# A change to a kernel

A Trainium2 kernel in raw Bass. Each change is traced through the code before it is run; then its result is given, and at the end why.

## The inputs

From the reference program:

~~~python
D_MODEL = 1024
BATCH = 1
SEQ = 1024
DEPTH = 1
N_HEADS_ATTN = 8
N_KV_GROUPS = 2
HEADS_PER_GROUP = N_HEADS_ATTN // N_KV_GROUPS
HEAD_DIM = 64
ATTN_WIDTH = N_HEADS_ATTN * HEAD_DIM
KV_WIDTH = N_KV_GROUPS * HEAD_DIM
CMP_BLOCK = 32
CMP_STRIDE = 16
CMP_HIDDEN = 2 * HEAD_DIM
SEL_BLOCK = 64
N_SEL = 16
WINDOW = 512
SEL_QCHUNK = 32
WIN_QBLOCK = 128
ROPE_THETA = 10000.0
FORCE_SCORE = 1.0e4
MASK_VALUE = -1.0e30
SSM_WIDTH = 256
SSM_GROUP = 16
SSM_GROUPS = SSM_WIDTH // SSM_GROUP
SSM_STATE = 64
DT_MIN = 0.001
DT_MAX = 0.1
NORM_EPS = 1e-6
N_BRANCHES = 2
IN_SPLITS = (ATTN_WIDTH, 6 * KV_WIDTH, 3 * N_HEADS_ATTN, ATTN_WIDTH,
             SSM_WIDTH, SSM_WIDTH, N_BRANCHES * D_MODEL)
IN_WIDTH = sum(IN_SPLITS)
IN_OFFSETS = tuple(int(v) for v in np.cumsum(IN_SPLITS)[:-1])
kernel_name = "hybrid_nsa_s5_gated_block"
~~~

The reference program's inputs, by name, type and shape:

~~~text
x: float32 [1, 1024, 1024]
c: float32 [1, 1024]
w_ada: float32 [1, 1024, 3072]
b_ada: float32 [1, 3072]
norm_gain: float32 [1, 1024]
w_in: float32 [1, 1024, 4376]
pe_cmp_k: float32 [1, 32, 64]
w_cmp_k1: float32 [1, 2048, 128]
b_cmp_k1: float32 [1, 128]
w_cmp_k2: float32 [1, 128, 64]
pe_cmp_v: float32 [1, 32, 64]
w_cmp_v1: float32 [1, 2048, 128]
b_cmp_v1: float32 [1, 128]
w_cmp_v2: float32 [1, 128, 64]
lam_re: float32 [1, 16, 64]
lam_im: float32 [1, 16, 64]
log_dt: float32 [1, 16]
b_re: float32 [1, 16, 64, 16]
b_im: float32 [1, 16, 64, 16]
c_re: float32 [1, 16, 16, 64]
c_im: float32 [1, 16, 16, 64]
d_skip: float32 [1, 256]
w_glu: float32 [1, 256, 512]
w_proj_attn: float32 [1, 512, 1024]
w_proj_ssm: float32 [1, 256, 1024]
w_out: float32 [1, 1024, 1024]
final_gain: float32 [1024]
~~~

## The kernel

This version passes the check below. Parts that the changes do not touch are left out, as marked.

~~~python
import math
import numpy as np
import concourse.bass as bass
from concourse import mybir
P = 128
SEQ = 1024
D_MODEL = 1024
KT = D_MODEL // P
ST = SEQ // P
HALF = 512
NC_HALF = SEQ // HALF
HEADS, GROUPS, HD = 8, 2, 64
HPG = HEADS // GROUPS
CMP_BLOCK, CMP_STRIDE = 32, 16
NCMP = (SEQ - CMP_BLOCK) // CMP_STRIDE + 1
PAIRS = CMP_BLOCK // 2
CMP_HIDDEN = 2 * HD
WIN_TILES = 512 // P
EPS = 1e-6
MASK = -1.0e30
MAX_FLOOR = -1.0e29
TINY = 1.0e-30
SG, SC, SS = 16, 16, 64
SW = SG * SC
SSM_T = SG // 2
CH = 8
NCH = SEQ // CH
IN_W = 4376
COL_Q, COL_KV, COL_GATE, COL_U, COL_ZS, COL_MA, COL_MS = 0, 512, 1280, 1816, 2072, 2328, 3352
NGATE = 3 * HEADS
ROUND = 1.5 * 2.0 ** 23
TWO_PI_1, TWO_PI_2, TWO_PI_3 = 6.28125, 0.0019350051879882812, 3.019915981956753e-07
SIN_2PI = 6.2831845
VW = HD + 2
PROWS = 56
CHUNKS = [(COL_U, 256), (COL_ZS, 256), (COL_Q, 256), (COL_Q + 256, 256), (COL_KV, 256),
          (COL_GATE, 280), (COL_GATE + 280, 256), (COL_KV + 256, 256), (COL_KV + 512, 256)]
U_, ZS_, Q0_, Q1_, KC_, Z0_, Z1_, KS_, KW_ = range(9)
CW = 280
R_H = 16544
R_K = R_H + 65536
R_V = R_K + 32768
R_Q = R_V + 8448
R_Z = R_Q + 16384
R_O = R_Z + 16384
R_W = R_O + 8192
R_C = R_W + 5 * CW * 4 * KT
# ... lines 48 to 69 left out
    def __init__(self, eng, sem):
        self.eng, self.sem, self.n = eng, sem, 0
    def mark(self, ins):
        self.n += 1
        ins.then_inc(self.sem, 1)
    def wait(self):
        self.eng.wait_ge(self.sem, self.n)
    def link(self, ins):
        self.mark(ins)
        self.wait()
# ... lines 80 to 94 left out
LAG = 3
# ... lines 96 to 126 left out
        parts = [[("ND", n, 0), ("ND", n, 1)] for n in norm]
# ... lines 128 to 140 left out
def build(nc, x, c, w_ada, b_ada, norm_gain, w_in, pe_cmp_k, w_cmp_k1, b_cmp_k1, w_cmp_k2,
# ... lines 142 to 144 left out
    F, R, B = mybir.dt.float32, mybir.dt.float32r, mybir.dt.bfloat16
    ALU, ACT, AX = mybir.AluOpType, mybir.ActivationFunctionType, mybir.AxisListType
    def at(name, shape, dt, offset):
        return nc.alloc_sbuf_tensor_at(name, shape, dt, offset=offset)
    def f(ap):
        return ap.bitcast(F)
    ada = at("ada", [P, KT, 2048], F, R_H)
    ht_hi = at("ht_hi", [P, KT, SEQ], R, R_H)
    ht_lo = at("ht_lo", [P, KT, SEQ], R, R_H + 32768)
    xs = at("xs", [P, ST, D_MODEL], F, R_K)
    xt = at("xt", [P, KT, SEQ], F, R_Q)
# ... lines 156 to 163 left out
    whi = [at(f"whi{s}", [P, KT, CW], R, R_W + KT * CW * 4 * (1 + s)) for s in range(2)]
    wlo = [at(f"wlo{s}", [P, KT, CW], R, R_W + KT * CW * 4 * (3 + s)) for s in range(2)]
# ... lines 166 to 168 left out
    def const(name, shape, dt, size=4):
        n = size * int(np.prod(shape[1:]))
        t = at(name, shape, dt, top[0])
        top[0] += (n + 31) // 32 * 32
        return t
# ... lines 174 to 193 left out
    modc = const("modc", [P, 2 * KT], F)
    g1 = const("g1", [P, KT], F)
# ... lines 196 to 219 left out
    gt = [at(f"gt{r}", [P, SSM_T, P], F, R_K + 9216 + 4096 * r) for r in range(2)]
    toep = at("toep", [P, SG, P], F, R_K + 17408)
    b_r = at("b_r", [P, SSM_T, NCH], F, R_K + 25600)
    gs = [at(f"gs{r}", [P, SSM_T, CH, SC], F, R_K + 17408 + 4096 * r) for r in range(2)]
    klag = at("klag", [SC, SG, CH * SC], F, R_Z)
    b_i = at("b_i", [P, SSM_T, NCH], F, R_Z)
    zi = at("zi", [P, SSM_T, NCH], F, R_Z + 4096)
    zr = at("zr", [P, SSM_T, NCH], F, R_K + 9216)
    utok = at("utok", [P, SG, CH, SC], F, R_Q)
    ut = at("ut", [P, SG, NCH], F, R_Z + 8192)
    ecos = at("ecos", [P, SSM_T, NCH], F, R_V)
    esin = at("esin", [P, SSM_T, NCH], F, R_V + 4096)
    etmp = at("etmp", [P, SSM_T, NCH], F, R_Q + 8192)
    etmp2 = at("etmp2", [P, SSM_T, NCH], F, R_Q + 12288)
    ytok = at("ytok", [P, CH, SW], F, R_V)
    yt = at("yt", [P, 2, SEQ], F, R_Z)
# ... lines 236 to 252 left out
    NPT = 4
# ... lines 254 to 259 left out
    NW = 12
# ... lines 261 to 284 left out
    bank = [nc.alloc_psum_tensor(f"bank{i}", [P, HALF], F) for i in range(2)]
    slc_max = nc.alloc_psum_tensor("slc_max", [P, SEQ], F)
    win_max = nc.alloc_psum_tensor("win_max", [P, SEQ], F)
    bank += [slc_max[:, 0:HALF], slc_max[:, HALF:SEQ], win_max[:, 0:HALF], win_max[:, HALF:SEQ]]
    bank += [nc.alloc_psum_tensor(f"bank{i}", [P, HALF], F) for i in (6, 7)]
    bank = [b[:, :] for b in bank]
    def max_no(h, i):
        return ST * h + i
    def other_max(h, i):
        return slc_max if h == 0 and i % 2 else win_max
    names = {}
    def sem(name):
        names[name] = nc.alloc_semaphore(name)
        return names[name]
    units, plan, b7_after = attention_plan()
    NU = len(units)
# ... lines 301 to 307 left out
    s_xtr, s_mod = sem("s_xtr"), sem("s_mod")
    s_h32, s_hhi, s_hlo = sem("s_h32"), sem("s_hhi"), sem("s_hlo")
    s_whi, s_wlo = sem("s_whi"), sem("s_wlo")
    s_unit = sem("s_unit")
    s_evd, s_eva = sem("s_evd"), sem("s_eva")
    s_tr, s_trf = sem("s_tr"), sem("s_trf")
    s_ch_d, s_ch_a, s_ch_p = sem("s_ch_d"), sem("s_ch_a"), sem("s_ch_p")
    s_masks = sem("s_masks")
    s_one = {}
    def once(name):
        if name not in s_one:
            s_one[name] = sem("s_" + name)
        return s_one[name]
    unit_list = [(w, i) for w in range(9) for i in range(4 if w == ZS_ else ST)]
    unit_no = {u: n for n, u in enumerate(unit_list)}
    reads_d = {U_: False, ZS_: False, Q0_: True, Q1_: True, KC_: True, Z0_: True, Z1_: False,
               KS_: True, KW_: True}
    reads_a = {U_: True, ZS_: True, Q0_: False, Q1_: False, KC_: True, Z0_: True, Z1_: True,
               KS_: False, KW_: False}
    def read_count(table, n):
        return sum(1 for w, _ in unit_list[:n] if table[w])
    def unit_bank(n):
        w, i = unit_list[n]
        if w == U_:
            return bank[i // 2][:, (i % 2) * 256:(i % 2) * 256 + 256]
        return bank[4 + (n - ST) % 4]
    FILLS = (["gt"] * 4 + ["klag"] * 4 + ["ut"] * 4 + ["bu"] * 4 + ["y"] * 4 + ["yt"] * 4
             + ["kc"] * 8 + ["ks"] * 8 + ["q"] * 2 + ["kw"] * 8)
    EARLY = ST + 2
    first = {}
    for n, name in enumerate(FILLS):
        first.setdefault(name, n)
    def key_fill(m):
        return first["ks"] + m if m < ST else first["kw"] + m - ST
    C_RE, C_IM = c_re[0], c_im[0]
    with nc.Block() as block:
        @block.sync
        def _(sp):
            def load_ada(k):
                sp.dma_start(ada[:, k, :], w_ada[0, P * k:P * k + P, 0:2048]).then_inc(s_blk[k], 16)
            def load_x(i):
                sp.dma_start(xs[:, i, :], x[0, P * i:P * i + P, :]).then_inc(s_x[i], 16)
            w_view = w_in[0].rearrange("(k p) n -> p k n", p=P)
            def load_w(w):
                c0, n = CHUNKS[w]
                sp.dma_start(wraw[:, :, 0:n], w_view[:, :, c0:c0 + n]).then_inc(s_raw, 16)
# ... lines 354 to 365 left out
            sp.dma_start(aug[:, :], t_aug).then_inc(s_small, 16)
            for w in range(len(CHUNKS)):
                if w >= 1:
                    sp.wait_ge(s_whi, w)
                    sp.wait_ge(s_wlo, w)
                    load_w(w)
                if w == Q1_:
                    sp.wait_ge(once("lags"), 1)
                    for i in range(CH):
                        sp.dma_start(toep[SC * i:SC * i + SC, :, SC * i:CH * SC], klag[:, :, 0:(CH - i) * SC])\
                          .then_inc(once("toep"), 16)
                    sp.wait_ge(s_tr, first["bu"] + 4)
                    sp.dma_start(wglu[:, :, :], w_glu[0].rearrange("(k p) n -> p k n", p=P))\
                      .then_inc(once("wglu"), 16)
                if w == Z1_:
                    sp.wait_ge(once("gluo"), 4)
                    for r, (a, b, pe) in enumerate(((w_cmp_k1, w_cmp_k2, pe_cmp_k),
                                                    (w_cmp_v1, w_cmp_v2, pe_cmp_v))):
                        sp.dma_start(w1[r][:, :, :], a[0].rearrange("(m p) n -> p m n", p=P))\
                          .then_inc(once("cmpw"), 16)
                    sp.wait_ge(s_tr, first["kc"] + 8)
                    for r, (b, pe, b1) in enumerate(((w_cmp_k2, pe_cmp_k, b_cmp_k1),
                                                     (w_cmp_v2, pe_cmp_v, b_cmp_v1))):
                        sp.dma_start(w2[r][:, :], b[0]).then_inc(once("cmpw"), 16)
                        sp.dma_start(pec[r][:, :], pe[0].rearrange("(m l) d -> (l d) m", l=2),
                                     allow_slow_non_contiguous=True).then_inc(once("cmpw"), 16)
                        sp.dma_start(b1c[r][:, :], b1[0].rearrange("(p a) -> p a", a=1),
                                     allow_slow_non_contiguous=True).then_inc(once("cmpw"), 16)
            def slot_parts(n):
                nb, kind = divmod(n, 2)
                gate = COL_MA if kind == 0 else COL_MS
                proj = w_proj_attn if kind == 0 else w_proj_ssm
                kp = 4 if kind == 0 else 2
                return nb, gate, proj, kp
# ... lines 400 to 436 left out
        def _(pool):
            ch = Chain(pool, s_ch_p)
            def tt(o, a, b, op):
                return nc.gpsimd.tensor_tensor(o, a, b, op)
            nc.gpsimd.memset(onesq[:, :], 1.0).then_inc(once("vc0"), 1)
            nc.gpsimd.memset(f(vchi[:, :, :]), 0.0).then_inc(once("vc0"), 1)
            nc.gpsimd.memset(f(vclo[:, :, :]), 0.0).then_inc(once("vc0"), 1)
            sl = dict(allow_slow_non_contiguous=True)
            pool.dma_start(ramp[:, :], t_ramp.to_broadcast([P, 160])).then_inc(s_ssmp, 16)
            for gp in range(2):
                half = slice(SS * gp, SS * gp + SS)
                for dst, src in ((bb[0], b_re), (bb[1], b_im)):
                    pool.dma_start(dst[half, :, :], src[0].rearrange("(t g) s c -> g s t c", g=2)[gp], **sl)\
                        .then_inc(s_ssmp, 16)
            pool.dma_start(dcol[:, :], d_skip[0].rearrange("(g c) -> c g", g=SG), **sl).then_inc(s_ssmp, 16)
            for r, src in enumerate((C_RE, C_IM)):
                for t in range(SSM_T):
# ... lines 454 to 467 left out
            J = [P, SSM_T, 9]
# ... lines 469 to 487 left out
            ch.link(tt(ci, ai, lr, ALU.mult))
            ch.link(tt(ta, nr, li, ALU.mult))
            tt(ci, ci, ta, ALU.subtract).then_inc(once("den"), 1)
            pool.wait_ge(once("rden"), 1)
            ch.link(tt(cr, cr, tc, ALU.mult))
            ch.link(tt(ci, ci, tc, ALU.mult))
            S3 = [P, SSM_T, SC]
            crb, cib = cr.unsqueeze(2).to_broadcast(S3), ci.unsqueeze(2).to_broadcast(S3)
            tmp3 = at("tmp3", S3, F, R_V + 5824)[:, :, :]
            for r, (a, b, op) in enumerate(((0, 1, ALU.subtract), (1, 0, ALU.add))):
                ch.link(tt(bbar[r][:, :, :], crb, bb[a][:, :, :], ALU.mult))
                ch.link(tt(tmp3, cib, bb[b][:, :, :], ALU.mult))
                ch.link(tt(bbar[r][:, :, :], bbar[r][:, :, :], tmp3, op))
            G4 = [P, SSM_T, CH, SC]
            def pw_rev(q):
                return pw[:, q, :, 7::-1].unsqueeze(3).to_broadcast(G4)
            def bb4(q):
                return bbar[q][:, :, :].unsqueeze(2).to_broadcast(G4)
            pool.wait_ge(s_xtr, 16)
            gtmp = b_r[:, :, :].rearrange("p t (j c) -> p t j c", c=SC)
            for r, (a, b, op) in enumerate(((0, 1, ALU.subtract), (1, 0, ALU.add))):
                ch.link(tt(gs[r][:, :, :, :], pw_rev(4), bb4(a), ALU.mult))
                ch.link(tt(gtmp, pw_rev(5), bb4(b), ALU.mult))
                tt(gs[r][:, :, :, :], gs[r][:, :, :, :], gtmp, op).then_inc(once("gs"), 1)
                pool.wait_ge(once("gs"), r + 1)
# ... lines 513 to 515 left out
            def pw9(q):
                return pw[:, q, :, :].unsqueeze(3).to_broadcast(C4)
            def ct4(q):
                return ct[q][:, :, :].unsqueeze(2).to_broadcast(C4)
            ch.link(tt(cp[0][:, :, :, :], pw9(4), ct4(0), ALU.mult))
            ch.link(tt(ctmp[:, :, :, :], pw9(5), ct4(1), ALU.mult))
            ch.link(tt(cp[0][:, :, :, :], cp[0][:, :, :, :], ctmp[:, :, :, :], ALU.subtract))
            ch.link(tt(cp[1][:, :, :, :], pw9(5), ct4(0), ALU.mult))
            ch.link(tt(ctmp[:, :, :, :], pw9(4), ct4(1), ALU.mult))
            ch.link(tt(cp[1][:, :, :, :], cp[1][:, :, :, :], ctmp[:, :, :, :], ALU.add))
            nc.gpsimd.tensor_scalar(cp[1][:, :, :, :], cp[1][:, :, :, :], -1.0, None, ALU.mult)\
                .then_inc(once("cp"), 1)
            pool.wait_ge(s_tr, first["gt"] + 4)
            ch.link(nc.gpsimd.memset(toep[:, :, :], 0.0))
            ch.link(nc.gpsimd.tensor_copy(tb, pw[:, 1, :, 8]))
            ch.link(nc.gpsimd.tensor_copy(ta, pw[:, 0, :, 8]))
            E3 = [P, SSM_T, NCH]
            pool.wait_ge(s_hlo, KT)
            ch.link(tt(etmp[:, :, :], ta.unsqueeze(2).to_broadcast(E3),
                       ramp[:, 0:NCH].unsqueeze(1).to_broadcast(E3), ALU.mult))
            ch.link(nc.gpsimd.tensor_scalar(etmp2[:, :, :], etmp[:, :, :], ROUND, -ROUND, ALU.add, ALU.add))
            tt(etmp[:, :, :], etmp[:, :, :], etmp2[:, :, :], ALU.subtract).then_inc(once("eang"), 1)
            pool.wait_ge(once("eang"), 1)
            pool.wait_ge(s_trf, first["klag"] + 4)
            dtmp = at("dtmp", [SC, SG, SC], F, R_K + 30208)
            ch.link(tt(dtmp[:, :, :], ident[0:SC, 0:SC].unsqueeze(1).to_broadcast([SC, SG, SC]),
                       dcol[:, :].unsqueeze(2).to_broadcast([SC, SG, SC]), ALU.mult))
            tt(klag[:, :, 0:SC], klag[:, :, 0:SC], dtmp[:, :, :], ALU.add).then_inc(once("lags"), 1)
            pool.wait_ge(once("lags"), 1)
            pool.wait_ge(once("efn"), 2)
            ch.link(tt(ecos[:, :, :], ecos[:, :, :], ecos[:, :, :], ALU.mult))
            nc.gpsimd.tensor_scalar(ecos[:, :, :], ecos[:, :, :], -2.0, 1.0, ALU.mult, ALU.add)\
                .then_inc(once("ecos"), 1)
            def split_w(w):
                n = CHUNKS[w][1]
                pool.wait_ge(s_whi, w + 1)
                tt(wlo[w % 2][:, :, 0:n], wraw[:, :, 0:n], f(whi[w % 2][:, :, 0:n]), ALU.subtract).then_inc(s_wlo, 1)
            split_w(4)
            split_w(5)
# ... lines 555 to 569 left out
            for step in [("PQ", 0)] + plan:
                if step[0] == "PQ":
# ... lines 572 to 576 left out
                    pool.wait_ge(once("qhi"), step[1] + 1)
                    nc.gpsimd.tensor_copy(qc1[:, :, 1, :], f(qc1[:, :, 0, :])).then_inc(once("qdup"), 1)
                elif step[0] == "S" and units[step[1] % NU][0] == 0:
                    e = step[1]
# ... lines 581 to 625 left out
        def _(act):
            ch = Chain(act, s_ch_a)
            def a(o, i, fn=ACT.Copy, **kw):
                return nc.scalar.activation(o, i, fn, **kw)
# ... lines 630 to 648 left out
            for cc in range(NC_HALF):
                for k in range(0, KT, 2):
                    n = KT * cc + k
                    act.wait_ge(s_xtr, n + 1)
                    a(xt[:, k, cc * HALF:(cc + 1) * HALF], bank[4 + n % 4]).then_inc(once("xta"), 1)
            act.wait_ge(once("pw_arg"), 1)
            a(pw[:, 1, :, :], pw[:, 1, :, :], ACT.Exp).then_inc(once("pw_fn"), 1)
            a(pw[:, 2, :, :], pw[:, 0, :, :], ACT.Sin, scale=SIN_2PI / 2).then_inc(once("pw_fn"), 1)
            a(pw[:, 3, :, :], pw[:, 0, :, :], ACT.Sin, scale=SIN_2PI).then_inc(once("pw_fn"), 1)
            def split_w(w):
                n = CHUNKS[w][1]
                act.wait_ge(s_raw, 16 * (w + 1))
                if w >= 2:
                    act.wait_ge(s_unit, unit_no[(w - 1, 0)])
                a(whi[w % 2][:, :, 0:n], wraw[:, :, 0:n]).then_inc(s_whi, 1)
            split_w(0)
            act.wait_ge(s_mod, 1)
            a(mrow[:, :], bank[0]).then_inc(once("mrow"), 1)
            for r in range(2):
                act.wait_ge(once("ctr"), 1)
                a(ct[r][:, :, :], bank[4][:, P * r:P * r + P].rearrange("p (t c) -> p t c", t=SSM_T))\
                    .then_inc(once("ctev"), 1)
            def fill(n):
                act.wait_ge(s_tr, n + 1)
                return bank[n % 2]
            for k in range(KT):
                act.wait_ge(s_h32, k + 1)
                a(ht_hi[:, k, :], xt[:, k, :]).then_inc(s_hhi, 1)
            split_w(1)
            for i in range(ST):
                act.wait_ge(s_unit, ST)
                if i == 0:
                    act.wait_ge(s_hlo, KT)
                a(utok[:, :, i, :], unit_bank(i).rearrange("p (g c) -> p g c", g=SG)).then_inc(s_eva, 1)
            split_w(2)
            for i in range(4):
                nb, cc = divmod(i, 2)
                n = unit_no[(ZS_, i)]
                act.wait_ge(s_unit, n + 1)
                if i == 0:
                    act.wait_ge(s_masks, 3)
                a(so[:, nb, cc * HALF:(cc + 1) * HALF], unit_bank(n), ACT.Silu).then_inc(s_eva, 1)
            for q in range(4):
                r, th = divmod(q, 2)
                bk = fill(first["gt"] + q)
                a(gt[r][:, 4 * th:4 * th + 4, :], bk.rearrange("p (t s) -> p t s", t=4)).then_inc(s_trf, 1)
            split_w(3)
            kl = klag[:, :, :].rearrange("p (t g) s -> p g t s", g=2)
            for q in range(4):
                gp, th = divmod(q, 2)
                bk = fill(first["klag"] + q)
                a(kl[:, gp, 4 * th:4 * th + 4, :], bk[0:SC, :].rearrange("p (t s) -> p t s", t=4)).then_inc(s_trf, 1)
            for q in range(4):
                bk = fill(first["ut"] + q)
                a(ut[:, 4 * q:4 * q + 4, :], bk.rearrange("p (g s) -> p g s", g=4)).then_inc(s_trf, 1)
            act.wait_ge(once("eang"), 1)
            a(ecos[:, :, :], etmp[:, :, :], ACT.Sin, scale=SIN_2PI / 2).then_inc(once("efn"), 1)
            a(esin[:, :, :], etmp[:, :, :], ACT.Sin, scale=SIN_2PI).then_inc(once("efn"), 1)
            for q in range(4):
                r, th = divmod(q, 2)
                bk = fill(first["bu"] + q)
                dst = (b_r, b_i)[r]
                if q == 2:
                    act.wait_ge(once("toep"), 16 * CH)
                a(dst[:, 4 * th:4 * th + 4, 1:NCH], bk.rearrange("p (t s) -> p t s", t=4)[:, :, 0:NCH - 1])\
                    .then_inc(s_trf, 1)
            split_w(4)
            for q in range(4):
# ... lines 717 to 720 left out
                yv = ytok[:, :, :].rearrange("p j (t g c) -> p g t j c", g=2, c=SC)
                a(yv[:, gp, 4 * th:4 * th + 4, :, :], bk.rearrange("p (t j c) -> p t j c", t=4, c=SC)).then_inc(s_trf, 1)
            split_w(5)
            for q in range(4):
                ctile, jh = divmod(q, 2)
                bk = fill(first["yt"] + q)
                if q == 0:
                    act.wait_ge(s_trf, first["y"] + 4)
                a(yt[:, ctile, :].rearrange("p (n j) -> p j n", j=CH)[:, 4 * jh:4 * jh + 4, :],
                  bk.rearrange("p (j n) -> p j n", j=4), ACT.Gelu_apprx_tanh).then_inc(s_trf, 1)
            def kc_values(i):
                n = unit_no[(KC_, i)]
                act.wait_ge(s_evd, read_count(reads_d, n + 1))
                if i >= 4:
                    act.wait_ge(s_tr, first["kc"] + 4)
                src = unit_bank(n)[:, P:2 * P].rearrange("p (g d) -> p g d", g=GROUPS)
                a(catc[i % 4][:, 1, :, :, :], src.unsqueeze(2).to_broadcast([P, GROUPS, 2, HD])).then_inc(s_eva, 1)
            def token_rows(hf):
                for q in range(4):
                    bk = fill(first["kc"] + 4 * hf + q)
                    r, g = divmod(q, 2)
                    a(t2[0:HD, r, g, hf * HALF:(hf + 1) * HALF], bk[0:HD, :]).then_inc(once("t2a"), 1)
            for i in range(4):
                kc_values(i)
# ... lines 745 to 753 left out
            for w in (Z0_, Z1_):
                for i in range(ST):
# ... lines 756 to 759 left out
                    n = unit_no[(w, i)]
                    act.wait_ge(s_unit, n + 1)
                    if w == Z0_:
                        act.wait_ge(s_evd, read_count(reads_d, n + 1))
# ... lines 764 to 766 left out
                    c0 = 0 if w == Z0_ else 256
                    a(zs[:, i, c0:c0 + 256], unit_bank(n)[:, o:o + 256], ACT.Silu).then_inc(s_eva, 1)
                if w == Z0_:
                    split_w(7)
# ... lines 771 to 779 left out
            def attention_step(step):
                if step[0] == "PQ":
                    h = step[1]
                    if h == 0:
                        act.wait_ge(s_unit, unit_no[(KW_, 0)])
                        act.wait_ge(once("qrot"), 2 * ST)
                    if h == 1:
                        act.wait_ge(s_tr, first["q"] + 2)
                    if h >= 2:
                        act.wait_ge(once("qt"), 2 * h - 2)
# ... lines 790 to 818 left out
            for m in range(2 * ST + 1):
                if m < 2 * ST:
# ... lines 821 to 823 left out
                    if m >= 2:
                        act.wait_ge(s_tr, key_fill(m - 2) + 1)
                    a(kcat[m % 2][:, :, 0, :], rt1[:, 0:P].rearrange("p (g d) -> p g d", g=GROUPS))\
                        .then_inc(once("khi"), 1)
                if m == ST + 1:
                    for hf in range(2):
                        bk = fill(first["q"] + hf)
                        act.wait_ge(s_trf, first["q"] + hf)
                        a(q1[0][:, hf * HALF:(hf + 1) * HALF], bk).then_inc(s_trf, 1)
                if m >= 1:
                    b, i = divmod(m - 1, ST)
# ... lines 835 to 839 left out
            def split_d(n):
                rows = KT + (4 if n % 2 == 0 else 2)
                act.wait_ge(once(f"draw{n % 2}"), 32 * (n // 2 + 1))
                if n >= 2:
                    act.wait_ge(once("dgate"), 2 * (n - 1))
                    act.wait_ge(once("dproj"), 2 * (n - 1))
                a(dhi[n % 2][:, 0:rows, :], draw[n % 2][:, 0:rows, :]).then_inc(once("dhi"), 1)
# ... lines 847 to 887 left out
        def _(dve):
            ch = Chain(dve, s_ch_d)
            V = nc.vector
            def tt(o, a, b, op):
                return V.tensor_tensor(o, a, b, op)
# ... lines 893 to 906 left out
            for b in range(2):
                for k in range(1, KT, 2):
                    n = KT * b + k
                    dve.wait_ge(s_xtr, n + 1)
                    V.tensor_copy(xt[:, k, b * HALF:(b + 1) * HALF], bank[4 + n % 4]).then_inc(once("xtd"), 1)
            dve.wait_ge(s_id, 16)
            V.tensor_copy(identb[:, :], ident[:, :]).then_inc(once("identb"), 1)
            dve.wait_ge(once("den"), 1)
            V.reciprocal(sm[:, 9, :], sm[:, 8, :]).then_inc(once("rden"), 1)
            dve.wait_ge(s_whi, 1)
            tt(wlo[0][:, :, 0:256], wraw[:, :, 0:256], f(whi[0][:, :, 0:256]), ALU.subtract).then_inc(s_wlo, 1)
            dve.wait_ge(once("pcol"), 1)
            dve.wait_ge(once("mcol"), 1)
            mcol = bank[5].rearrange("p (q r) -> p r q", q=4)[:, ::32, :]
            ch.link(tt(modc[:, :].rearrange("p (b q) -> p b q", b=4), mcol,
                       bcol.rearrange("p (b q) -> p b q", b=4), ALU.add))
            ch.link(V.scalar_tensor_tensor(out=g1[:, :], in0=modc[:, KT:2 * KT], scalar=1.0, in1=gcol,
                                           op0=ALU.add, op1=ALU.mult))
            dve.wait_ge(once("xta"), 8)
            def h_lo(k):
                dve.wait_ge(s_hhi, k + 1)
                tt(ht_lo[:, k, :], xt[:, k, :], f(ht_hi[:, k, :]), ALU.subtract).then_inc(s_hlo, 1)
            def split_w(w):
                n = CHUNKS[w][1]
                dve.wait_ge(s_whi, w + 1)
                tt(wlo[w % 2][:, :, 0:n], wraw[:, :, 0:n], f(whi[w % 2][:, :, 0:n]), ALU.subtract).then_inc(s_wlo, 1)
            for k in range(KT):
                V.tensor_scalar(xt[:, k, :], xt[:, k, :], g1[:, k:k + 1], modc[:, k:k + 1], ALU.mult, ALU.add)\
                    .then_inc(s_h32, 1)
                if k >= 1:
                    h_lo(k - 1)
            h_lo(KT - 1)
            split_w(1)
            dve.wait_ge(s_small, 16 * 5)
            V.tensor_copy(maskb[:, :, :], mload[:, :, :]).then_inc(s_masks, 1)
            V.tensor_copy(cmpq[:, :, :], cqload[:, :, :]).then_inc(s_masks, 1)
            V.tensor_copy(cmpt[:, :], ctload[:, :]).then_inc(s_masks, 1)
            split_w(2)
            split_w(3)
            def rotate(src, i, width, last_read=True):
                hn = width // HD
                v = src[:, 0:width].rearrange("p (h a d) -> p h a d", h=hn, a=2)
                a1 = rt1[:, 0:width].rearrange("p (h a d) -> p h a d", h=hn, a=2)
                a2 = rt2[:, 0:width].rearrange("p (h a d) -> p h a d", h=hn, a=2)
                shp = [P, hn, 2, HD // 2]
                cv = rope[:, i, 0, :].rearrange("p (a d) -> p a d", a=2).unsqueeze(1).to_broadcast(shp)
                sv = rope[:, i, 1, :].rearrange("p (a d) -> p a d", a=2).unsqueeze(1).to_broadcast(shp)
                ch.mark(tt(a1, v, cv, ALU.mult))
                ins = tt(a2, v[:, :, ::-1, :], sv, ALU.mult)
                if last_read:
                    ins.then_inc(s_evd, 1)
                else:
                    ch.mark(ins)
            def q_chunk(w, between=iter(())):
                for _ in range(8):
                    next(between, None)
                for i in range(ST):
                    n = unit_no[(w, i)]
                    dve.wait_ge(s_unit, n + 1)
                    if w == Q0_ and i == 0:
                        dve.wait_ge(s_tr, first["ut"] + 4)
                    if w == Q1_ and i == 0:
                        dve.wait_ge(once("efn"), 2)
                    if (w, i) != (Q0_, 0):
                        dve.wait_ge(once("qrot"), ST * (w - Q0_) + i)
                    rotate(unit_bank(n), i, 256)
                    dve.wait_ge(s_evd, read_count(reads_d, n + 1))
# ... lines 974 to 1002 left out
            q_chunk(Q0_)
            dve.wait_ge(s_trf, first["bu"] + 4)
            dve.wait_ge(once("ecos"), 1)
            q_chunk(Q1_, states())
            def kc_keys(i):
                n = unit_no[(KC_, i)]
                dve.wait_ge(s_unit, n + 1)
                if i == 0:
                    dve.wait_ge(s_trf, first["yt"] + 4)
                if i >= 1:
                    dve.wait_ge(once("kcat"), i)
# ... lines 1014 to 1017 left out
                if i >= 4:
                    dve.wait_ge(s_tr, first["kc"] + 4)
                shp = [P, GROUPS, 2, HD]
                ch.wait()
# ... lines 1022 to 1025 left out
            def next_rows(hf):
                for q in range(4):
                    fl = first["kc"] + 4 * hf + q
                    r, g = divmod(q, 2)
                    dve.wait_ge(s_tr, fl + 1)
                    dve.wait_ge(once("t2a"), 4 * hf + q + 1)
                    lo = hf * HALF
                    s0 = 1 if hf == 0 else 0
                    V.tensor_copy(t2[HD:P, r, g, lo + s0 - 1:lo + HALF - 1], bank[fl % 2][HD:P, s0:HALF])\
                        .then_inc(s_trf, 1)
            for i in range(4):
                kc_keys(i)
# ... lines 1038 to 1046 left out
            for i in range(ST):
                if i == 3:
                    next_rows(1)
                n = unit_no[(Z0_, i)]
                dve.wait_ge(s_unit, n + 1)
                V.tensor_copy(gates[:, i, :], unit_bank(n)[:, 0:NGATE]).then_inc(s_evd, 1)
            for r in range(2):
                dve.wait_ge(once("pe"), 2)
# ... lines 1055 to 1082 left out
            def weights_low(e):
                br, n = units[e % NU][0], units[e % NU][4] - units[e % NU][3]
                w, wh = pt[e % NPT], phi[e % NPT]
                if br == 0:
                    return
                dve.wait_ge(once("exp"), 2 * e + 2)
                tt(plo[e % NPT][:, 0:n], w[:, 0:n], f(wh[:, 0:n]), ALU.subtract).then_inc(once("plo"), 1)
# ... lines 1090 to 1162 left out
            def key_rows(m):
                b, i = divmod(m, ST)
                fl = key_fill(m)
                dve.wait_ge(s_tr, fl + 1)
                dve.wait_ge(once("k1"), m + 1)
                V.tensor_copy(k2[b][0:HD, :, P * i:P * i + P],
                              bank[fl % 2][0:HD, 0:2 * P].rearrange("p (g s) -> p g s", g=GROUPS))\
                    .then_inc(s_trf, 1)
# ... lines 1171 to 1201 left out
            def split_d(n):
                rows = KT + (4 if n % 2 == 0 else 2)
                dve.wait_ge(once("dhi"), n + 1)
                tt(dlo[n % 2][:, 0:rows, :], draw[n % 2][:, 0:rows, :], f(dhi[n % 2][:, 0:rows, :]), ALU.subtract)\
                    .then_inc(once("dlo"), 1)
# ... lines 1207 to 1237 left out
            def split_m(i):
                dve.wait_ge(once("mhi"), i + 1)
                tt(mlo[i % 2][:, :, :], mt[:, :, P * i:P * i + P], f(mhi[i % 2][:, :, :]), ALU.subtract)\
                    .then_inc(once("mlo"), 1)
            for k in range(KT):
                dve.wait_ge(once("ohi"), k + 1)
                tt(olo[:, k, :], oraw[:, k, :], f(ohi[:, k, :]), ALU.subtract).then_inc(once("olo"), 1)
                if k == 0:
                    split_m(0)
# ... lines 1247 to 1274 left out
        def _(pe):
            T = nc.tensor
            def mm(o, l, r, start, stop, **kw):
                return T.matmul(o, l, r, start=start, stop=stop, **kw)
            def tr(o, i, rows=P):
                return T.transpose(o, i, ident[0:rows, 0:rows])
            def three(o, parts, start=True, stop=True, **kw):
                n = 3 * len(parts)
                m = 0
                for lh, ll, rh, rl in parts:
                    for l, r in ((lh, rh), (lh, rl), (ll, rh)):
                        ins = mm(o, l, r, start and m == 0, stop and m == n - 1, **kw)
                        m += 1
                return ins
            def ada_mm(k):
                pe.wait_ge(s_blk[k], 16)
                for j in range(4):
                    ins = mm(bank[0][32 * j:32 * j + 32, :], scol[:, k, :], ada[:, k, j * HALF:(j + 1) * HALF],
                             k == 0, k == KT - 1)
                return ins
            pe.wait_ge(s_id, 16)
            pe.wait_ge(s_prow, 16 * 6)
            pe.wait_ge(once("dtx"), 1)
            tr(bank[3][:, 0:PROWS], prow[0:PROWS, :], PROWS).then_inc(once("ptr"), 1)
            for n in range(16):
                cc, k = divmod(n, KT)
# ... lines 1301 to 1307 left out
                for q in range(4):
                    ins = tr(bank[4 + n % 4][:, P * q:P * q + P], xs[:, 4 * cc + q, P * k:P * k + P])
                ins.then_inc(s_xtr, 1)
            pe.wait_ge(s_silu, 1)
            for k in range(KT):
# ... lines 1313 to 1320 left out
            pe.wait_ge(once("mrow"), 1)
            for q in range(4):
                ins = tr(bank[5][:, P * q:P * q + P], mrow[:, P * q:P * q + P])
            ins.then_inc(once("mcol"), 1)
            def bank_free(n):
                m = n - 4
                if m < ST:
                    return
                if read_count(reads_d, m + 1):
                    pe.wait_ge(s_evd, read_count(reads_d, m + 1))
                pe.wait_ge(s_eva, read_count(reads_a, m + 1))
            def fill_free(n):
                if n >= 2:
                    pe.wait_ge(s_trf, n - 1)
            pe.wait_ge(s_whi, 1)
            pe.wait_ge(s_wlo, 1)
            for k in range(KT):
                pe.wait_ge(s_hlo, k + 1)
                for j in range(ST):
                    tok = slice(j, SEQ, CH)
                    parts = ((ht_hi, whi[0]), (ht_hi, wlo[0]), (ht_lo, whi[0]))
                    for m, (l, r) in enumerate(parts):
                        ins = mm(unit_bank(j), l[:, k, tok], r[:, k, 0:256],
                                 k == 0 and m == 0 and j % 2 == 0, k == KT - 1 and m == 2,
                                 skip_group_check=True)
            ins.then_inc(s_unit, ST)
            def project(w, tiles=range(ST)):
                pe.wait_ge(s_whi, w + 1)
                pe.wait_ge(s_wlo, w + 1)
                wh, wl = whi[w % 2], wlo[w % 2]
                for i in tiles:
                    n = unit_no[(w, i)]
                    bank_free(n)
                    if w == ZS_:
                        nb, cc = divmod(i, 2)
                        cs, ts = slice(P * nb, P * nb + P), slice(cc * HALF, (cc + 1) * HALF)
                        ins = three(unit_bank(n), [(wh[:, k, cs], wl[:, k, cs], ht_hi[:, k, ts], ht_lo[:, k, ts])
                                                   for k in range(KT)])
                    else:
                        width, ts = CHUNKS[w][1], slice(P * i, P * i + P)
                        ins = three(unit_bank(n)[:, 0:width],
                                    [(ht_hi[:, k, ts], ht_lo[:, k, ts], wh[:, k, 0:width], wl[:, k, 0:width])
                                     for k in range(KT)])
                    ins.then_inc(s_unit, 1)
            project(ZS_, range(4))
            pe.wait_ge(once("gs"), 2)
            pe.wait_ge(s_eva, ST)
            for q in range(4):
                r, th = divmod(q, 2)
                n = first["gt"] + q
                fill_free(n)
                for t in range(4):
                    ins = tr(bank[n % 2][:, P * t:P * t + P],
                             gs[r][:, 4 * th + t, :, :].rearrange("p j c -> p (j c)"))
                ins.then_inc(s_tr, 1)
            pe.wait_ge(once("cp"), 1)
            for q in range(4):
# ... lines 1378 to 1381 left out
                for m in range(4):
                    t = 4 * th + m
                    for r in range(2):
                        ins = mm(bank[n % 2][0:SC, P * m:P * m + P], bbar[r][s, t, :],
                                 cp[r][s, t, 0:CH, :].rearrange("p j c -> p (j c)"), r == 0, r == 1)
                ins.then_inc(s_tr, 1)
            for q in range(4):
                n = first["ut"] + q
                fill_free(n)
                for m in range(4):
                    ins = tr(bank[n % 2][:, P * m:P * m + P],
                             utok[:, 4 * q + m, :, :].rearrange("p j c -> p (j c)"))
                ins.then_inc(s_tr, 1)
            project(Q0_)
            pe.wait_ge(s_trf, first["ut"] + 4)
            for q in range(4):
                r, th = divmod(q, 2)
                n = first["bu"] + q
                fill_free(n)
                for m in range(4):
                    t = 4 * th + m
                    for gp in range(2):
                        ins = mm(bank[n % 2][SS * gp:SS * gp + SS, P * m:P * m + P],
                                 gt[r][:, t, SS * gp:SS * gp + SS], ut[:, 2 * t + gp, :], True, True)
                ins.then_inc(s_tr, 1)
            project(Q1_)
            pe.wait_ge(once("rot"), 1)
            pe.wait_ge(once("toep"), 16 * CH)
            for q in range(4):
                n = first["y"] + q
# ... lines 1412 to 1414 left out
                for m in range(4):
# ... lines 1416 to 1420 left out
                    ins = mm(o, ut[:, g, :], toep[:, g, :], False, True)
                ins.then_inc(s_tr, 1)
            project(KC_, range(4))
            pe.wait_ge(s_trf, first["y"] + 4)
            for q in range(4):
                ctile, jh = divmod(q, 2)
                n = first["yt"] + q
                fill_free(n)
                for m in range(4):
                    ins = tr(bank[n % 2][:, P * m:P * m + P], ytok[:, 4 * jh + m, P * ctile:P * ctile + P])
                ins.then_inc(s_tr, 1)
            project(KC_, range(4, ST))
            pe.wait_ge(once("wglu"), 16)
            pe.wait_ge(s_trf, first["yt"] + 4)
            for n in range(4):
                nb, cc = divmod(n, 2)
# ... lines 1437 to 1446 left out
            for hf in range(2):
                pe.wait_ge(once("kcat"), 4 * (hf + 1))
                pe.wait_ge(s_eva, read_count(reads_a, unit_no[(KC_, 4 * hf + 3)] + 1))
                for q in range(4):
                    r, g = divmod(q, 2)
# ... lines 1452 to 1454 left out
                    for m in range(4):
                        ins = tr(bank[n % 2][:, P * m:P * m + P],
                                 catc[m][:, r, g, :, :].rearrange("p a d -> p (a d)"))
                    ins.then_inc(s_tr, 1)
                project(Z0_, range(3) if hf == 0 else range(3, ST))
            pe.wait_ge(once("cmpw"), 16 * 8)
            pe.wait_ge(s_trf, first["kc"] + 8)
            for r in range(2):
                o = bank[r][:, 0:GROUPS * NCMP].rearrange("p (g n) -> p g n", g=GROUPS)
# ... lines 1464 to 1473 left out
            mm(bank[2][:, 2:2 + GROUPS * NCMP], w2d[:, :, :].rearrange("p a d -> p (a d)"), hid[0][:, :],
               True, True).then_inc(once("kcps"), 1)
            pe.wait_ge(once("hidev"), 2)
            for r0 in (0, HD):
# ... lines 1478 to 1671 left out
                    def project_part():
                        for cc in range(NC_HALF):
                            m = 2 * n + cc
                            ts = slice(cc * HALF, (cc + 1) * HALF)
                            if m >= 4:
                                pe.wait_ge(once("dmul"), m - 3)
                            three(bank[2 * (m % 4) + 1],
                                  [(wh[:, KT + k, :], wl[:, KT + k, :], bh[:, k, ts], bl[:, k, ts])
                                   for k in range(kp)]).then_inc(once("dproj"), 1)
                    def gate_part():
                        for cc in range(NC_HALF):
                            m = 2 * n + cc
                            ts = slice(cc * HALF, (cc + 1) * HALF)
                            three(bank[2 * (m % 4)],
                                  [(wh[:, k, :], wl[:, k, :], ht_hi[:, k, ts], ht_lo[:, k, ts])
                                   for k in range(KT)]).then_inc(once("dgate"), 1)
# ... lines 1688 to 1720 left out
_INS = ["x", "c", "w_ada", "b_ada", "norm_gain", "w_in", "pe_cmp_k", "w_cmp_k1", "b_cmp_k1", "w_cmp_k2",
        "pe_cmp_v", "w_cmp_v1", "b_cmp_v1", "w_cmp_v2", "lam_re", "lam_im", "log_dt", "b_re", "b_im",
        "c_re", "c_im", "d_skip", "w_glu", "w_proj_attn", "w_proj_ssm", "w_out", "final_gain"]
def kernel(**inputs):
# ... lines 1725 to 1728 left out
    for name, a in list(((n, inputs[n]) for n in _INS)) + list(shape_tables().items()):
        a = np.ascontiguousarray(a)
        arrays[f"in_{name}"] = a
        args[name] = nc.dram_tensor(f"in_{name}", a.shape, mybir.dt.from_np(a.dtype), kind="ExternalInput").ap()
    out = nc.dram_tensor("out", (1, SEQ, D_MODEL), mybir.dt.float32, kind="ExternalOutput").ap()
# ... lines 1734 to 1737 left out
~~~

## The check

Each version is built for the chip and then run in the instruction-level simulator with its race detector on. The run must end, and the outputs must be finite and agree with the reference within bounds. A version can fail by a data race, a semaphore race, a deadlock, NaN or inf, wrong values, a read of memory that it has not written, or a refusal by the build. The simulator fills memory that was never written with NaN and refuses most reads of bytes that still belong to an earlier tile.

## Change 1, to the kernel above

~~~diff
--- before.py
+++ after.py
@@ -225,7 +225,7 @@
     b_i = at("b_i", [P, SSM_T, NCH], F, R_Z)
     zi = at("zi", [P, SSM_T, NCH], F, R_Z + 4096)
     zr = at("zr", [P, SSM_T, NCH], F, R_K + 9216)
-    utok = at("utok", [P, SG, CH, SC], F, R_Q)
+    ur = at("ur", [P, 2, CH, NCH], F, R_Q)
     ut = at("ut", [P, SG, NCH], F, R_Z + 8192)
     ecos = at("ecos", [P, SSM_T, NCH], F, R_V)
     esin = at("esin", [P, SSM_T, NCH], F, R_V + 4096)
@@ -318,20 +318,24 @@
         if name not in s_one:
             s_one[name] = sem("s_" + name)
         return s_one[name]
-    unit_list = [(w, i) for w in range(9) for i in range(4 if w == ZS_ else ST)]
+    UU = 4
+    unit_list = [(w, i) for w in range(9) for i in range(4 if w in (U_, ZS_) else ST)]
     unit_no = {u: n for n, u in enumerate(unit_list)}
     reads_d = {U_: False, ZS_: False, Q0_: True, Q1_: True, KC_: True, Z0_: True, Z1_: False,
                KS_: True, KW_: True}
     reads_a = {U_: True, ZS_: True, Q0_: False, Q1_: False, KC_: True, Z0_: True, Z1_: True,
                KS_: False, KW_: False}
+    NH = KT + 1
+    def h_parts(k):
+        return [slice(0, HALF), slice(HALF, SEQ)] if k == 0 else [slice(0, SEQ)]
     def read_count(table, n):
         return sum(1 for w, _ in unit_list[:n] if table[w])
     def unit_bank(n):
         w, i = unit_list[n]
         if w == U_:
-            return bank[i // 2][:, (i % 2) * 256:(i % 2) * 256 + 256]
-        return bank[4 + (n - ST) % 4]
-    FILLS = (["gt"] * 4 + ["klag"] * 4 + ["ut"] * 4 + ["bu"] * 4 + ["y"] * 4 + ["yt"] * 4
+            return bank[i]
+        return bank[4 + (n - UU) % 4]
+    FILLS = (["gt"] * 4 + ["klag"] * 4 + ["bu"] * 4 + ["y"] * 4 + ["yt"] * 4
              + ["kc"] * 8 + ["ks"] * 8 + ["q"] * 2 + ["kw"] * 8)
     EARLY = ST + 2
     first = {}
@@ -340,6 +344,7 @@
     def key_fill(m):
         return first["ks"] + m if m < ST else first["kw"] + m - ST
     C_RE, C_IM = c_re[0], c_im[0]
+    ud = nc.dram_tensor("ud", (SW, CH, NCH), F, kind="Internal").ap()
     with nc.Block() as block:
         @block.sync
         def _(sp):
@@ -369,6 +374,14 @@
                     sp.wait_ge(s_whi, w)
                     sp.wait_ge(s_wlo, w)
                     load_w(w)
+                if w == Q0_:
+                    for ct_ in range(2):
+                        sp.wait_ge(s_eva, 2 * (ct_ + 1))
+                        sp.dma_start(ud[P * ct_:P * ct_ + P], ur[:, ct_, :, :]).then_inc(once("uw"), 16)
+                    sp.wait_ge(once("uw"), 32)
+                    for j in range(CH):
+                        sp.dma_start(ut[SC * j:SC * j + SC, :, :], ud.rearrange("(g c) j n -> j c g n", c=SC)[j])\
+                          .then_inc(once("ut"), 16)
                 if w == Q1_:
                     sp.wait_ge(once("lags"), 1)
                     for i in range(CH):
@@ -491,6 +504,7 @@
             pool.wait_ge(once("rden"), 1)
             ch.link(tt(cr, cr, tc, ALU.mult))
             ch.link(tt(ci, ci, tc, ALU.mult))
+            pool.wait_ge(s_hlo, NH)
             S3 = [P, SSM_T, SC]
             crb, cib = cr.unsqueeze(2).to_broadcast(S3), ci.unsqueeze(2).to_broadcast(S3)
             tmp3 = at("tmp3", S3, F, R_V + 5824)[:, :, :]
@@ -503,7 +517,6 @@
                 return pw[:, q, :, 7::-1].unsqueeze(3).to_broadcast(G4)
             def bb4(q):
                 return bbar[q][:, :, :].unsqueeze(2).to_broadcast(G4)
-            pool.wait_ge(s_xtr, 16)
             gtmp = b_r[:, :, :].rearrange("p t (j c) -> p t j c", c=SC)
             for r, (a, b, op) in enumerate(((0, 1, ALU.subtract), (1, 0, ALU.add))):
                 ch.link(tt(gs[r][:, :, :, :], pw_rev(4), bb4(a), ALU.mult))
@@ -525,17 +538,16 @@
             ch.link(tt(cp[1][:, :, :, :], cp[1][:, :, :, :], ctmp[:, :, :, :], ALU.add))
             nc.gpsimd.tensor_scalar(cp[1][:, :, :, :], cp[1][:, :, :, :], -1.0, None, ALU.mult)\
                 .then_inc(once("cp"), 1)
-            pool.wait_ge(s_tr, first["gt"] + 4)
-            ch.link(nc.gpsimd.memset(toep[:, :, :], 0.0))
             ch.link(nc.gpsimd.tensor_copy(tb, pw[:, 1, :, 8]))
             ch.link(nc.gpsimd.tensor_copy(ta, pw[:, 0, :, 8]))
             E3 = [P, SSM_T, NCH]
-            pool.wait_ge(s_hlo, KT)
             ch.link(tt(etmp[:, :, :], ta.unsqueeze(2).to_broadcast(E3),
                        ramp[:, 0:NCH].unsqueeze(1).to_broadcast(E3), ALU.mult))
             ch.link(nc.gpsimd.tensor_scalar(etmp2[:, :, :], etmp[:, :, :], ROUND, -ROUND, ALU.add, ALU.add))
             tt(etmp[:, :, :], etmp[:, :, :], etmp2[:, :, :], ALU.subtract).then_inc(once("eang"), 1)
             pool.wait_ge(once("eang"), 1)
+            pool.wait_ge(s_tr, first["gt"] + 4)
+            ch.link(nc.gpsimd.memset(toep[:, :, :], 0.0))
             pool.wait_ge(s_trf, first["klag"] + 4)
             dtmp = at("dtmp", [SC, SG, SC], F, R_K + 30208)
             ch.link(tt(dtmp[:, :, :], ident[0:SC, 0:SC].unsqueeze(1).to_broadcast([SC, SG, SC]),
@@ -672,14 +684,17 @@
                 act.wait_ge(s_tr, n + 1)
                 return bank[n % 2]
             for k in range(KT):
-                act.wait_ge(s_h32, k + 1)
-                a(ht_hi[:, k, :], xt[:, k, :]).then_inc(s_hhi, 1)
+                for m, cols in enumerate(h_parts(k)):
+                    act.wait_ge(s_h32, m + 1 if k == 0 else k + 2)
+                    a(ht_hi[:, k, cols], xt[:, k, cols]).then_inc(s_hhi, 1)
             split_w(1)
-            for i in range(ST):
-                act.wait_ge(s_unit, ST)
+            for i in range(UU):
+                ct_, cc = divmod(i, 2)
+                act.wait_ge(s_unit, UU)
                 if i == 0:
-                    act.wait_ge(s_hlo, KT)
-                a(utok[:, :, i, :], unit_bank(i).rearrange("p (g c) -> p g c", g=SG)).then_inc(s_eva, 1)
+                    act.wait_ge(s_hlo, NH)
+                a(ur[:, ct_, :, 64 * cc:64 * cc + 64], unit_bank(i).rearrange("p (n j) -> p j n", j=CH))\
+                    .then_inc(s_eva, 1)
             split_w(2)
             for i in range(4):
                 nb, cc = divmod(i, 2)
@@ -688,19 +703,16 @@
                 if i == 0:
                     act.wait_ge(s_masks, 3)
                 a(so[:, nb, cc * HALF:(cc + 1) * HALF], unit_bank(n), ACT.Silu).then_inc(s_eva, 1)
+            split_w(Q1_)
             for q in range(4):
                 r, th = divmod(q, 2)
                 bk = fill(first["gt"] + q)
                 a(gt[r][:, 4 * th:4 * th + 4, :], bk.rearrange("p (t s) -> p t s", t=4)).then_inc(s_trf, 1)
-            split_w(3)
             kl = klag[:, :, :].rearrange("p (t g) s -> p g t s", g=2)
             for q in range(4):
                 gp, th = divmod(q, 2)
                 bk = fill(first["klag"] + q)
                 a(kl[:, gp, 4 * th:4 * th + 4, :], bk[0:SC, :].rearrange("p (t s) -> p t s", t=4)).then_inc(s_trf, 1)
-            for q in range(4):
-                bk = fill(first["ut"] + q)
-                a(ut[:, 4 * q:4 * q + 4, :], bk.rearrange("p (g s) -> p g s", g=4)).then_inc(s_trf, 1)
             act.wait_ge(once("eang"), 1)
             a(ecos[:, :, :], etmp[:, :, :], ACT.Sin, scale=SIN_2PI / 2).then_inc(once("efn"), 1)
             a(esin[:, :, :], etmp[:, :, :], ACT.Sin, scale=SIN_2PI).then_inc(once("efn"), 1)
@@ -924,15 +936,17 @@
                                            op0=ALU.add, op1=ALU.mult))
             dve.wait_ge(once("xta"), 8)
             def h_lo(k):
-                dve.wait_ge(s_hhi, k + 1)
-                tt(ht_lo[:, k, :], xt[:, k, :], f(ht_hi[:, k, :]), ALU.subtract).then_inc(s_hlo, 1)
+                for m, cols in enumerate(h_parts(k)):
+                    dve.wait_ge(s_hhi, m + 1 if k == 0 else k + 2)
+                    tt(ht_lo[:, k, cols], xt[:, k, cols], f(ht_hi[:, k, cols]), ALU.subtract).then_inc(s_hlo, 1)
             def split_w(w):
                 n = CHUNKS[w][1]
                 dve.wait_ge(s_whi, w + 1)
                 tt(wlo[w % 2][:, :, 0:n], wraw[:, :, 0:n], f(whi[w % 2][:, :, 0:n]), ALU.subtract).then_inc(s_wlo, 1)
             for k in range(KT):
-                V.tensor_scalar(xt[:, k, :], xt[:, k, :], g1[:, k:k + 1], modc[:, k:k + 1], ALU.mult, ALU.add)\
-                    .then_inc(s_h32, 1)
+                for cols in h_parts(k):
+                    V.tensor_scalar(xt[:, k, cols], xt[:, k, cols], g1[:, k:k + 1], modc[:, k:k + 1], ALU.mult, ALU.add)\
+                        .then_inc(s_h32, 1)
                 if k >= 1:
                     h_lo(k - 1)
             h_lo(KT - 1)
@@ -942,7 +956,6 @@
             V.tensor_copy(cmpq[:, :, :], cqload[:, :, :]).then_inc(s_masks, 1)
             V.tensor_copy(cmpt[:, :], ctload[:, :]).then_inc(s_masks, 1)
             split_w(2)
-            split_w(3)
             def rotate(src, i, width, last_read=True):
                 hn = width // HD
                 v = src[:, 0:width].rearrange("p (h a d) -> p h a d", h=hn, a=2)
@@ -962,9 +975,11 @@
                     next(between, None)
                 for i in range(ST):
                     n = unit_no[(w, i)]
+                    if w == Q0_ and i == 2:
+                        split_w(Q1_)
                     dve.wait_ge(s_unit, n + 1)
                     if w == Q0_ and i == 0:
-                        dve.wait_ge(s_tr, first["ut"] + 4)
+                        dve.wait_ge(once("uw"), 32)
                     if w == Q1_ and i == 0:
                         dve.wait_ge(once("efn"), 2)
                     if (w, i) != (Q0_, 0):
@@ -1324,7 +1339,7 @@
             ins.then_inc(once("mcol"), 1)
             def bank_free(n):
                 m = n - 4
-                if m < ST:
+                if m < UU:
                     return
                 if read_count(reads_d, m + 1):
                     pe.wait_ge(s_evd, read_count(reads_d, m + 1))
@@ -1335,15 +1350,16 @@
             pe.wait_ge(s_whi, 1)
             pe.wait_ge(s_wlo, 1)
             for k in range(KT):
-                pe.wait_ge(s_hlo, k + 1)
-                for j in range(ST):
-                    tok = slice(j, SEQ, CH)
-                    parts = ((ht_hi, whi[0]), (ht_hi, wlo[0]), (ht_lo, whi[0]))
+                pe.wait_ge(s_hlo, 1 if k == 0 else k + 2)
+                for i in (0, 2, 1, 3):
+                    ct_, cc = divmod(i, 2)
+                    if k == 0 and i == 1:
+                        pe.wait_ge(s_hlo, 2)
+                    cs, ts = slice(P * ct_, P * ct_ + P), slice(cc * HALF, (cc + 1) * HALF)
+                    parts = ((whi[0], ht_hi), (whi[0], ht_lo), (wlo[0], ht_hi))
                     for m, (l, r) in enumerate(parts):
-                        ins = mm(unit_bank(j), l[:, k, tok], r[:, k, 0:256],
-                                 k == 0 and m == 0 and j % 2 == 0, k == KT - 1 and m == 2,
-                                 skip_group_check=True)
-            ins.then_inc(s_unit, ST)
+                        ins = mm(unit_bank(i), l[:, k, cs], r[:, k, ts], k == 0 and m == 0, k == KT - 1 and m == 2)
+            ins.then_inc(s_unit, UU)
             def project(w, tiles=range(ST)):
                 pe.wait_ge(s_whi, w + 1)
                 pe.wait_ge(s_wlo, w + 1)
@@ -1363,8 +1379,9 @@
                                      for k in range(KT)])
                     ins.then_inc(s_unit, 1)
             project(ZS_, range(4))
+            project(Q0_)
             pe.wait_ge(once("gs"), 2)
-            pe.wait_ge(s_eva, ST)
+            pe.wait_ge(s_eva, UU)
             for q in range(4):
                 r, th = divmod(q, 2)
                 n = first["gt"] + q
@@ -1385,15 +1402,7 @@
                         ins = mm(bank[n % 2][0:SC, P * m:P * m + P], bbar[r][s, t, :],
                                  cp[r][s, t, 0:CH, :].rearrange("p j c -> p (j c)"), r == 0, r == 1)
                 ins.then_inc(s_tr, 1)
-            for q in range(4):
-                n = first["ut"] + q
-                fill_free(n)
-                for m in range(4):
-                    ins = tr(bank[n % 2][:, P * m:P * m + P],
-                             utok[:, 4 * q + m, :, :].rearrange("p j c -> p (j c)"))
-                ins.then_inc(s_tr, 1)
-            project(Q0_)
-            pe.wait_ge(s_trf, first["ut"] + 4)
+            pe.wait_ge(once("ut"), 16 * CH)
             for q in range(4):
                 r, th = divmod(q, 2)
                 n = first["bu"] + q
~~~

### Trace

1. The hunks, in order:
   - `utok` becomes `ur` [P,2,8,128] at R_Q.
   - U drops from 8 units to 4 (`UU`), with whole banks 0-3. `NH`=9 and `h_parts` split k=0. `unit_bank` uses n-UU, and FILLS loses "ut".
   - A DRAM tensor `ud` is added. SP copies `ur` to `ud` (`uw`), then `ud` to `ut` (`ut`).
   - Pool's `s_hlo` wait moves before bbar, its `s_xtr` wait goes, and the toep memset moves after `eang`.
   - ACT writes `ht_hi` in parts, evacuates U into `ur`, does split_w(Q1_) earlier, and loses the ut fills.
   - DVE writes parts, does split_w(Q1_) inside Q0 at i=2, and has a new Q0 gate on `uw`.
   - PE has a new U loop, project(Q0_) before gt, ut transposes removed, and a wait on `ut`.

2. Bytes of `ur`: 2·8·128·4 = 8192, so R_Q to R_Q+8192, exactly where `utok` lay. `etmp` starts at R_Q+8192. `xt` (32768 bytes) covers R_Q and R_Z, so is it dead before `ur` is written? ACT executes `act.wait_ge(s_hlo, NH)` before the first `ur` copy. All nine `h_lo` subtractions, the last readers of `xt`, have then finished. ACT's own reads of `xt` are ordered through `s_hhi`, which those subtractions waited on. Pool's `etmp` write follows the same wait, which now comes earlier.

3. Counts for `s_h32`, `s_hhi`, `s_hlo`. k=0 gives parts 1 and 2, k=1 gives 3, k=7 gives 9. ACT waits m+1 for k=0 and k+2 otherwise: 1, 2, 3, ..., 9. `h_lo` uses the same numbers. DVE issues both k=0 multiplies and k=1 before `h_lo(0)`, so the waits are met. PE waits 1 for k=0, whose i=0 and i=2 read columns 0:512 only. It waits 2 before i=1, the first use of 512:1024. For k=7 it waits 9. Each read follows its writer.

4. U matmuls. `whi[0][:, k, cs]` is 128 columns and the moving `ht_hi[:, k, ts]` is 512, giving [128,512], one full bank. Bank i is started only at k=0, m=0. Could four open groups clear one another? The Trainium skill's PSUM page limits a first-matmul clear to the one bank, and these are four banks, so no. `s_unit` gets 4 on the last matmul, and the TensorE page says matmuls complete in program order. Bank 0's `mrow` read is waited for. DVE's `pcol` wait precedes `s_hlo` 1, as it did before.

5. Unit numbers: ZS is 4-7, Q0 is 8-15, Q1 is 16-23. ZS uses banks 4-7. For n=4, m=0<4 returns, and those banks' readers precede `s_hlo`. For n=8, m=4: `s_eva` 5, the first ZS silu. For n=12, m=8: `s_evd` 1 and `s_eva` 8. For n=15, m=11: `s_evd` 4. Relative to each chunk, banks are as before, because both n and the offset fell by 4.

6. Layout through DRAM. ACT puts bank token 8n+j, half cc, at `ur[p, ct_, j, 64cc+n]`. `ud[128ct+p]` takes that row. The view `"(g c) j n -> j c g n"` at j is [16,16,128], written to partitions 16j+c. So `ut[16j+c, g, n]` holds token 8n+j of channel 16g+c. The old transpose of `utok[:, g, :, :]` as `(j c)` gave the same. For j=7 the partitions are 112-127, so all 128 are written. Partition slices come from dim 0 only.

7. Order of that DMA chain. SP waits `s_eva` 2, then 4: one increment per `ur` copy, in ACT order, and i=0,1 are ct 0. Two DMAs share `uw`, so could a partial count pass? The only waits are for 32, the full sum. The DMA page says the data has landed at the full count, so `ud` is written before the reads. The eight loads total 128, which PE awaits as `16 * CH`. `ut` sits at R_Z+8192 to R_Z+16384, clear of `klag` and `zi`; its old `xt` bytes are dead by step 2 through `s_eva`.

8. Deadlock around wraw. SP's w=2 iteration loads chunk 2, then waits for `s_eva` 4. ACT reaches the U copies after split_w(1), whose load was issued earlier. Then SP needs `s_whi` 3 and `s_wlo` 3 for chunk 3. ACT's split_w(2) waits `s_raw` 48 and `s_unit` 4, both met; DVE's split_w(2) precedes Q0. Chunk 3 loads; ACT's split_w(Q1_) waits `s_raw` 64 and `s_unit` 8, after ZS, so `whi[1]` and `wlo[1]` are free. DVE's split at Q0 i=2 waits `s_whi` 4, and ACT needs nothing from Q0 to produce that. PE's unit 12 needs `s_evd` 1, unit 14 needs 3, supplied once the split passes. No cycle.

9. The later chain. After Q0, PE waits `gs` 2. Pool's new early wait on `s_hlo` 9 needs DVE to have `rden` behind it, and `den` was already posted. The removed `s_xtr` 16 wait guarded `xs` under `gs` and `gtmp`; `s_hlo` 9 implies those transposes, since the modulation reads all of `xt`. Toep overlays `gs`; the memset still waits `s_tr` gt+4. `lags` waits klag evacuation, then SP copies toep. ACT's third bu fill waits toep, while PE's fourth bu fill needs only `s_trf` 10, ACT's first two. No cycle there either.

10. The removed PE wait `s_trf, first["ut"] + 4`: does anything now cover `gt`? bu starts at fill 8, and `fill_free(8)` waits `s_trf` 7, more than gt's 4. Dropping four fills keeps bank parity n%2. bu also overwrites `gtmp` bytes in `b_r`, but Pool's cp work ends before klag, which ACT evacuates first. ecos and esin in R_V still follow `eang` and the klag evacuations in ACT's queue.

11. DVE's Q0 gate fell from `s_tr` ut+4 to `uw` 32. Both prove the R_Q bytes have been read. The old wait also implied gt, klag and cp were done. Could Q0 write something these still use? The Q0 destination lines and `rt1`/`rt2` addresses are left out. Q1 keeps its `efn` wait for `etmp`, which suggests that Q0 stays in the lower half. No printed line shows an overlap, so this remains a residual risk.

12. Weighing: counts, layout, banks and waits all close. The riskiest new access is the `ud` round trip into `ut`, closed by `sp.wait_ge(once("uw"), 32)` and `pe.wait_ge(once("ut"), 16 * CH)`. The earlier Q0 start rests partly on unseen addresses. The forecast is a pass.

Verdict before the run: it passes the check (chance of passing: 82 in 100).

### Result

The version passed the check. It also gave the right result on a Trainium2 chip.

## Why change 1 passed

A near version deadlocked:

~~~text
DeadlockException: Deadlock detected!
simulate(): machine quiescent with 11 timeline(s) still parked — deadlock:
  Core 0: PE waits for DVE, DVE waits for ACT, ACT waits for PE.
  Core 0: PE is stuck at I-5226 (EventSemaphore, just before kernel.py:1292): s_evd (Sem135) is 0 and must be >= 1. DVE I-2695 (TensorTensor, kernel.py:904) would add 1, but comes 3 instructions after I-2691, where DVE is stuck; 47 more instructions would add to it.
  Core 0: DVE is stuck at I-2691 (TensorTensor, kernel.py:904): s_whi (Sem132) is 3 and must be >= 4. ACT I-1067 (Activation, kernel.py:641) would add 1, but comes 5 instructions after I-1058, where ACT is stuck; 5 more instructions would add to it.
[cut]
~~~

From that version to this one:

~~~diff
--- before.py
+++ after.py
@@ -704,9 +704,9 @@
                     act.wait_ge(s_masks, 3)
                 a(so[:, nb, cc * HALF:(cc + 1) * HALF], unit_bank(n), ACT.Silu).then_inc(s_eva, 1)
+            split_w(Q1_)
             for q in range(4):
                 r, th = divmod(q, 2)
                 bk = fill(first["gt"] + q)
                 a(gt[r][:, 4 * th:4 * th + 4, :], bk.rearrange("p (t s) -> p t s", t=4)).then_inc(s_trf, 1)
-            split_w(3)
             kl = klag[:, :, :].rearrange("p (t g) s -> p g t s", g=2)
             for q in range(4):
@@ -957,5 +957,4 @@
             V.tensor_copy(cmpt[:, :], ctload[:, :]).then_inc(s_masks, 1)
             split_w(2)
-            split_w(3)
             def rotate(src, i, width, last_read=True):
                 hn = width // HD
@@ -977,4 +976,6 @@
                 for i in range(ST):
                     n = unit_no[(w, i)]
+                    if w == Q0_ and i == 2:
+                        split_w(Q1_)
                     dve.wait_ge(s_unit, n + 1)
                     if w == Q0_ and i == 0:
~~~

The easiest break is the new PE order: `project(Q0_)` now runs before the gt fills. Unit 12 (Q0, i=4) needs `s_evd` 1 from DVE, and unit 14 needs 3, so DVE must progress on Q0 before any gt fill exists.

In the near version ACT ran `split_w(3)` after the four gt evacuations, and DVE ran its `split_w(3)` before Q0. The message shows the resulting cycle: PE waits with `s_evd` at 0, DVE waits at I-2691 with `s_whi` at 3 needing 4, and ACT waits for PE. ACT's own entry is cut; I-1058 is likely the first `fill(first["gt"] + q)` wait on `s_tr`, which PE raises only after Q0.

The passing version puts `split_w(Q1_)` before the gt loop on ACT. It waits for `s_raw` 64 and `s_unit` 8, meaning ZS is finished, and neither depends on Q0's evacuation. That line breaks the cycle. Moving DVE's split to `i == 2` alone would, by the counts, give only `s_evd` 2 and stall unit 14 (not run).

In the kernel before the change the late ACT split was safe because PE ran gt before `project(Q0_)`. The deciding rule, that each engine's queue stops at an unmet wait, is shown by the message together with the code.

The trace in hindsight. The forecast was right. Step 8 decided it: it found ACT's `split_w(Q1_)` gated by `s_raw` 64 and `s_unit` 8, with `whi` needing nothing from Q0, and tied this to units 12 and 14 needing `s_evd` 1 and 3. Those numbers recount correctly. Step 11 rested on left-out Q0 destination lines and guessed that Q0 stays in the lower half; the run reported no race or wrong value there, and the chip result was right, but the addresses remain unprinted.

To carry over. When a PE block is moved ahead of another whose results an engine waits for, check that this engine's earlier-queued waits do not hold back the splits that the moved block's bank readers need, counting the bank-free waits to the last unit.
